# A change to a kernel

A Trainium2 kernel in raw Bass. Each change is traced through the code before it is run; then its result is given, and at the end why.

## The inputs

From the reference program:

~~~python
D_MODEL = 2048
BATCH = 1
SEQ = 256
DEPTH = 1
Q_BLOCK = 128
ROPE_THETA = 10000.0
NORM_EPS = 1e-6
MLA_HEADS = 8
MLA_NOPE_DIM = 128
MLA_ROPE_DIM = 64
MLA_V_DIM = 128
MLA_Q_LORA = 512
MLA_KV_LORA = 256
MLA_OUT = MLA_HEADS * MLA_V_DIM
DIFF_HEADS = 4
DIFF_HEAD_DIM = 128
DIFF_V_DIM = 2 * DIFF_HEAD_DIM
DIFF_W = DIFF_HEADS * 2 * DIFF_HEAD_DIM
DIFF_OUT = DIFF_HEADS * DIFF_V_DIM
MIX_WIDTH = MLA_OUT + DIFF_OUT
IN_SPLITS = (MLA_Q_LORA, MLA_KV_LORA, MLA_ROPE_DIM, DIFF_W, DIFF_W, DIFF_W)
IN_WIDTH = sum(IN_SPLITS)
MEM_TOKENS = 256
X_HEADS = 4
X_HEAD_DIM = 128
X_WIDTH = X_HEADS * X_HEAD_DIM
FFN_HIDDEN = int(math.ceil(8 * D_MODEL / 3 / 256) * 256)
PLE_DIM = 256
HEAD_DIM = 128
ATTN_HEADS = 8
RET_HEADS = 8
ATTN_WIDTH = ATTN_HEADS * HEAD_DIM
RET_WIDTH = RET_HEADS * HEAD_DIM
MIX_WIDTH_2 = ATTN_WIDTH + RET_WIDTH
IN_COLS = 3 * ATTN_WIDTH + 4 * RET_WIDTH
D_FF = -(-(8 * D_MODEL) // (3 * 256)) * 256
MOBA_BLOCK = 256
MOBA_TOPK = 3
MOBA_Q_CHUNK = 32
def setup_inputs(seed=0):
    out = dict(first_inputs(seed))
    for name, value in second_inputs(seed + 1).items():
        if name != "x":
            out[name + "_2"] = value
    return out
def setup_inputs(seed=0):
    import zlib
    import numpy as np
    out = dict(_drawn_inputs(seed))
    spreads = {}
    factors = {'g_q_lat': 8.0,
     'g_kv_lat': 8.0,
     'g_diff_sub': 3.783,
     'g_xattn': 8.0,
     'g_mem': 8.0,
     'g_ffn': 3.384,
     'q_norm_2': 8.0,
     'k_norm_2': 8.0,
     'g_ret_2': 2.997,
     'g_ple_2': 22.25,
     'b_ple_gate_2': 200.0}
    for name, (base, spread) in spreads.items():
        noise = np.random.default_rng([zlib.crc32(name.encode()), seed]).standard_normal(out[name].shape)
        drawn = base * np.exp(spread * noise) if base else spread * noise
        out[name] = __import__('jax').numpy.asarray(drawn.astype(out[name].dtype))
    for name, factor in factors.items():
        out[name] = (out[name] * factor).astype(out[name].dtype)
    return out
~~~

## The kernel

This version passes the check below. Parts that the changes do not touch are left out, as marked.

~~~python
from contextlib import ExitStack, contextmanager
import numpy as np
import concourse.bass as bass
from concourse import mybir
F32 = mybir.dt.float32
F32R = mybir.dt.float32r
I32 = mybir.dt.int32
ALU = mybir.AluOpType
ACT = mybir.ActivationFunctionType
AX = mybir.AxisListType
P = 128
T = 256
TT = T // P
# ... lines 14 to 16 left out
NB = CB * P
UK = 2
UE = UK * NB
# ... lines 20 to 27 left out
assert sum(GROUPS) * NB == HID and max(GROUPS) * CB <= KC
# ... lines 29 to 33 left out
NBD = D // NB
VECTORS = (("g_mix", KC), ("g_q_lat", Q_LAT // P), ("g_kv_lat", KV_LAT // P), ("g_xattn", KC), ("g_mem", KC),
           ("g_ffn", KC), ("g_mix_2", KC), ("g_ffn_2", KC), ("g_ple_2", KC), ("g_ret_2", R_H), ("g_diff_sub", 2),
# ... lines 37 to 54 left out
U_IN = (Q_LAT + 3 * 1024) // NB * (KC // UK) + U_KV
# ... lines 56 to 58 left out
U_RES = D // NB * (KC // UK)
U_XO = D // NB * (CB // UK)
U_MLP = 2 * sum(GROUPS) * (KC // UK) + sum(D // NB * g * CB // UK for g in GROUPS)
U_IN2 = 14 * (KC // UK)
U_PLE = D // NB * (PLE // P // UK)
# ... lines 64 to 111 left out
SPLIT = ("mla", "cross", "moba")
def two_blocks(nc: bass.Bass, stream, mem_in, mem_tok, x_in, x_tok, p_in, decay_in, vectors, rows_in,
               head_rows, consts, tables, positions, out):
    with ExitStack() as ctx:
        def sb(name, shape, dt=F32):
            return ctx.enter_context(nc.sbuf_tensor(name, shape, dt))
        def sem(name):
            return ctx.enter_context(nc.semaphore(name))
        raw = sb("raw", [P, RING, UE])
        w_hi = sb("w_hi", [P, RING, UE], F32R)
        w_lo = sb("w_lo", [P, RING, UE], F32R)
        x = sb("x", [P, KC * T])
        norm_hi = sb("norm_hi", [P, KC * T], F32R)
        norm_lo = sb("norm_lo", [P, KC * T], F32R)
        mix_hi = sb("mix_hi", [P, KC * T], F32R)
        mix_lo = sb("mix_lo", [P, KC * T], F32R)
        heads = sb("heads", [P, 14 * BCOLS])
        tmp_a = sb("tmp_a", [P, BCOLS])
        tmp_b = sb("tmp_b", [P, BCOLS])
        tmp_c = sb("tmp_c", [P, BCOLS])
        tmp_d = sb("tmp_d", [P, BCOLS])
        tab = sb("tab", [P, 4 * T])
        vec = sb("vec", [P, VN])
        con = sb("con", [P, C_N])
        ones = sb("ones", [P, P])
        gain_rows = sb("gain_rows", [P, 2 * P])
        pos = sb("pos", [P, 2 * TT])
        r_head = sb("r_head", [P, 2, 4 * TT])
        r_tok = sb("r_tok", [P, 6, TT])
        ssq = sb("ssq", [P, 2, TT * NBD])
        lat_sq = sb("lat_sq", [P, 2, TT])
        head_sq = sb("head_sq", [P, 2, 4 * TT])
        lam = sb("lam", [P, 4])
        row_stats = sb("row_stats", [P, 6, 4])
        nmax, rowsum = row_stats[:, 0:3, :], row_stats[:, 3:6, :]
        acc = ctx.enter_context(nc.psum_tensor("acc", [P, 2, BCOLS], F32))
        pt = ctx.enter_context(nc.psum_tensor("pt", [P, 2, 2 * T], F32))
# ... lines 149 to 154 stand in the diff
        mem_landed = [sem(f"mem_landed{i}") for i in range(NBD + 2)]
        mem_tok_landed = sem("mem_tok_landed")
        decay_landed = [sem(f"decay_landed{i}") for i in range(2)]
        p_landed = sem("p_landed")
        vec_landed = sem("vec_landed")
        con_landed = sem("con_landed")
        gains_landed = sem("gains_landed")
        tab_landed = sem("tab_landed")
        ones_ready = sem("ones_ready")
        out_stored = sem("out_stored")
        w_hi_ready = sem("w_hi_ready")
        first_half_ready = sem("first_half_ready")
        first_half_landed = sem("first_half_landed")
        raw_read = sem("raw_read")
        w_used = sem("w_used")
        block_taken = sem("block_taken")
        block_turned = sem("block_turned")
        hidden_turned = sem("hidden_turned")
        x_turned = sem("x_turned")
        rows_turned = sem("rows_turned")
        kept_turned = sem("kept_turned")
        final_ready = sem("final_ready")
        mean_ready = sem("mean_ready")
        rows_ready = sem("rows_ready")
        squares_ready = sem("squares_ready")
        sums_done = sem("sums_done")
        root_ready = sem("root_ready")
        hi_ready = sem("hi_ready")
        kept_scaled = sem("kept_scaled")
        keys_scaled = sem("keys_scaled")
        keys_turned = sem("keys_turned")
        operand_ready = sem("operand_ready")
        rope_ready = sem("rope_ready")
        func_ready = sem("func_ready")
        heads_ready = sem("heads_ready")
        queries_ready = sem("queries_ready")
        first_queries = sem("first_queries")
# ... lines 192 to 211 left out
        def x_of(b):
            return x[:, :].rearrange("p (t d) -> p t d", t=TT)[:, :, b * NB:(b + 1) * NB]
        def tile_of(t, i):
            return t[:, i * NB:(i + 1) * NB]
        def by_tile(ap):
            return ap.rearrange("p (t n) -> p t n", t=TT)
        def row_of(first, b):
            row = heads[:, first * T + b * NB:first * T + (b + 1) * NB]
            return row.rearrange("p (o n) -> p o n", o=1).broadcast_to([P, TT, NB])
# ... lines 221 to 249 left out
        r_col, r_final, r_cross, r_lat, r_mem, r_square = (r_tok[:, i, :] for i in range(6))
# ... lines 251 to 257 left out
        NU = KC // UK
        Y, G_ROW, B_ROW, GAINED = RK, RG, 16, RQ
        cos_q, sin_q, cos_k, sin_k = (heads[:, (GAINED + i) * T:(GAINED + i + 1) * T] for i in range(4))
# ... lines 261 to 265 left out
        def _(sp):
# ... lines 267 to 274 left out
            load_mem(0)
            sp.dma_start(raw[:, 0, 0:NB], first_unit[:, 0:NB]).then_inc(first_half_landed, 16)
            load_mem(1)
            sp.dma_start(raw[:, 0, NB:], first_unit[:, NB:]).then_inc(raw_landed[0], 16)
            load(1, 1)
            load_mem(2)
            load(2, 2)
            load(3, 3)
            load_mem(3)
            for r in range(RING, 2 * RING):
                sp.wait_ge(raw_read, r - RING + 1)
                load(r, r - RING)
                if r % 2:
                    load_mem(4 + (r - RING) // 2)
            with sp.Fori(1, UNITS // RING - 1) as i:
                for s in range(RING):
                    sp.wait_ge(raw_read, i * RING + (s + 1))
                    load(i * RING + (RING + s), s)
            for r in range(UNITS // RING * RING, UNITS):
                sp.wait_ge(raw_read, r - RING + 1)
                load(r, r % RING)
            for b in range(NBD - 1):
                sp.wait_ge(out_ready, b + 1)
                sp.dma_start(out.rearrange("p (t d) -> p t d", t=TT)[:, :, b * NB:(b + 1) * NB], x_of(b))\
                    .then_inc(out_stored, 16)
            for t in range(TT):
                sp.wait_ge(out_ready, NBD + t)
                sp.dma_start(out[:, (t + 1) * D - NB:(t + 1) * D], x[:, (t + 1) * D - NB:(t + 1) * D])\
                    .then_inc(out_stored, 16)
            sp.wait_ge(out_stored, 16 * (NBD - 1 + TT))
        @block.gpsimd
        def _(pool):
            pool.wait_ge(mem_landed[2], 16)
            pool.dma_start(con[:, :], consts).then_inc(con_landed, 16)
            pool.dma_start(pos[:, TT:].bitcast(I32), positions).then_inc(con_landed, 16)
            pool.wait_ge(mem_landed[NBD + 1], 16)
# ... lines 311 to 318 stand in the diff
                pool.wait_ge(squares_ready, NBD + part * (2 + NBD // 2))
                pool.dma_start(x[:, half:], mem_tok[:, part * half:(part + 1) * half]).then_inc(mem_tok_landed, 16)
            pool.wait_ge(trans_done, MLA_H)
            pool.dma_start(x[:, :], x_tok).then_inc(x_tok_landed, 16)
            pool.wait_ge(rows_turned, N_ROTATED)
            pool.dma_start(tab[:, :], tables).then_inc(tab_landed, 16)
            def load_row(first, row, landed):
                pool.dma_start(heads[:, first * T:first * T + D],
                               rows_in[row:row + 1].broadcast_to([P, D])).then_inc(landed, 16)
            pool.wait_ge(head_split, MLA_H + X_H)
            load_row(G_ROW, ROWS.index("g_final"), final_landed)
            for half in range(2):
                pool.wait_ge(scores_done, N_MOBA + 4 * (half + 1))
                for i, first in enumerate((AQ, AK)):
                    pool.dma_start(chunks(heads, first + half * CB), block_of(decay_in, 2 * i + half))                        .then_inc(decay_landed[half], 16)
            pool.wait_ge(head_split, nth(len(JOBS), SPLIT))
            pool.dma_start(tab[:, 0:2 * T], p_in).then_inc(p_landed, 16)
            load_row(B_ROW, ROWS.index("b_ple_gate_2"), bias_landed)
        @block.tensor
        def _(pe):
            units, blocks, operands, evicts, rotated = (Tally() for _ in range(5))
            job = [0]
            norm, mix = (norm_hi, norm_lo), (mix_hi, mix_lo)
            def one_block(n_units, act, k0=0, token_major=False, need=None, mid=None, width=NB, per=UK,
                          part=None, back=0, halves=False):
                mids = mid or {}
                act_hi, act_lo = act
                part = part or range(n_units)
                if part[0] == 0:
                    blocks.add()
                    if blocks.fixed > 2:
                        pe.wait_ge(block_taken, blocks.value(2))
                    last_scored = [n for n in SCORED if SCORED[n] == blocks.fixed - 1]
                    if last_scored:
                        scores_read(last_scored[-1])
                slot = (blocks.fixed - 1 - back) % 2
                for ki in part:
                    units.add()
                    s = (units.fixed - 1) % RING
                    def passes(pairs, first, kks=range(min(per, KC - ki * per))):
                        for c in range(TT if token_major else CB):
                            for kk in kks:
                                k = k0 + ki * per + kk
                                clear = first and ki == 0 and kk == 0 and (token_major or c % 2 == 0)
                                for i, (w, a) in enumerate(pairs):
                                    if token_major:
                                        last = pe.matmul(acc[:, slot, c * NB:c * NB + width],
# ... lines 366 to 368 left out
                                    else:
                                        last = pe.matmul(acc[:, slot, c * T:(c + 1) * T],
                                                         w[:, s, kk * NB + c * P:kk * NB + (c + 1) * P],
# ... lines 372 to 382 left out
                    pe.wait_ge(raw_read, units.value())
# ... lines 384 to 387 left out
            def last_units(act):
                act_hi, act_lo = act
                slot, first = (blocks.fixed - 1) % 2, units.fixed
                for t in range(TT):
                    for u in range(2):
                        s = (first + u) % RING
                        if t == 0:
                            units.add()
                            pe.wait_ge(w_hi_ready, units.value())
                            pe.wait_ge(raw_read, units.value())
                        for kk in range(UK):
                            k = (NU - 2 + u) * UK + kk
                            for w, a in ((w_hi, act_hi), (w_hi, act_lo), (w_lo, act_hi)):
                                last = pe.matmul(acc[:, slot, t * NB:(t + 1) * NB],
                                                 a[:, k * T + t * P:k * T + (t + 1) * P],
                                                 w[:, s, kk * NB:(kk + 1) * NB], start=False, stop=u == 1,
# ... lines 404 to 434 left out
            def of_block(block):
                return lambda c, t: block[:, t * NB + c * P:t * NB + (c + 1) * P]
            def turn_x(b):
                return lambda: turn(lambda c, t: x_of(b)[:, t, c * P:(c + 1) * P])
# ... lines 439 to 584 left out
            def cross(need, behind):
# ... lines 586 to 589 left out
                def passes(ki, pairs, chunks_, clear):
                    for c in chunks_:
                        for kk in range(UK):
                            k = ki * UK + kk
                            for i, (w, a) in enumerate(pairs):
                                last = pe.matmul(acc[:, slot, c * T:(c + 1) * T],
                                                 w[:, (first + ki) % RING, kk * NB + c * P:kk * NB + (c + 1) * P],
# ... lines 597 to 600 left out
                def unit(ki, chunks_=range(CB)):
# ... lines 602 to 604 left out
                    pe.wait_ge(raw_read, first + ki + 1)
# ... lines 606 to 703 left out
        def _(act):
# ... lines 705 to 723 left out
            def during(n, at=None):
                for i in range(n):
                    split(1)
                    if at and i in at:
                        at[i]()
# ... lines 729 to 742 left out
            def turned_hi(b, name):
                act.wait_ge(block_turned, turned.add())
                hi_gained(both_pt, norm_hi, b, name)
# ... lines 746 to 761 left out
            def block_squares(dst, junk, parts, width, scale=None):
# ... lines 763 to 765 left out
                for t in range(TT):
                    for i in range(parts):
                        at = t * NB + i * width
# ... lines 769 to 772 left out
            def column_root(r):
                act.wait_ge(mean_ready, norms.add())
                act.activation(r, r, ACT.Sqrt).then_inc(root_ready, 1)
            def output(name, at):
                def squares(b):
                    wait_taken()
                    token_squares(x_of(b), 0, b, tmp_a)
                during(2 * NU, {**at, 11: lambda: squares(0), 15: lambda: squares(1)})
                for b in range(2, NBD):
                    during(NU, {0: lambda: x_hi_turned(0, name, tmp_d) if b == 2 else None,
                                5: lambda: x_hi_turned(b - 1, name)})
                    squares(b)
            def gate():
# ... lines 786 to 788 left out
                for t in range(TT):
                    last = act.activation(tile_of(tmp_d, t), tile_of(src, t), ACT.Sigmoid, scale=r_col[:, t:t + 1])
                last.then_inc(func_ready, 1)
            def mlp(name, next_name, at, final=False, beside=None):
# ... lines 793 to 799 left out
                for g, n in enumerate(GROUPS):
                    nd = n * CB // UK
                    if g == 0:
                        during(2 * NU - 3, at)
# ... lines 804 to 823 left out
                    for b in range(2 if n < CB else 0, NBD):
# ... lines 825 to 834 left out
                        if last:
                            wait_taken()
                            token_squares(x_of(b), 0, b, tmp_a)
# ... lines 838 to 865 left out
                dst = tmp_c[:, n % 2 * 2 * T:(n % 2 + 1) * 2 * T]
                if kind == "moba":
                    act.activation(dst[:, 0:T], pt[:, n % 2, 0:T], ACT.Copy)
                    last = act.activation(dst[:, T + P:], pt[:, n % 2, T + P:], ACT.Copy)
                else:
                    last = act.activation(dst, pt[:, n % 2, :], ACT.Copy)
                last.then_inc(probsT_ready, 1)
            def keep(n):
                kind, h = JOBS[n]
                act.wait_ge(head_done, n + 1)
                if kind in KEPT:
                    kept, junk, n_chunks = (DQ + 2 * h, DK + 2 * h, 2) if kind == "diff" else (RQ + h, RK + h, 1)
                    width = n_chunks * P
                    act.activation(chunks(heads, kept, n_chunks), po[:, n % 2, 0:TT * width], ACT.Copy)
                    for t in range(TT):
                        per = DIFF_H // 2 if kind == "diff" else R_H // 2
                        at = h % per * TT + t
                        last = act.activation(chunks(heads, junk, n_chunks)[:, t * width:(t + 1) * width],
                                              po[:, n % 2, t * width:(t + 1) * width], ACT.Square,
                                              accum_out=head_sq[:, h // per, at:at + 1])
                    last.then_inc(kept_ready, 1)
                else:
                    act.activation(chunks(mix_hi, h, 1), po[:, n % 2, 0:T], ACT.Copy).then_inc(hi_ready, 1)
            def load_table(func):
                act.activation(r_head[:, 0, 0:1], ones[:, 0:1], func)
            act.dma_start(vec[:, 0:VN], vectors).then_inc(vec_landed, 16)
            act.wait_ge(ones_ready, 1)
            load_table(ACT.Copy)
            act.wait_ge(vec_landed, 16)
            def mem_hi(i):
                at, end = MEM_PARTS[i]
                act.wait_ge(mem_landed[i], 16)
                for c in range(at, end):
                    last = act.activation(chunks(mix_hi, c, 1), chunks(heads, MEM_IN + c, 1), ACT.Copy,
                                          scale=gain("g_mem", c))
                last.then_inc(hi_ready, 1)
            def x_hi(b):
# ... lines 903 to 909 stand in the diff
                token_squares(by_tile(chunks(x, MEM_TOK + b % 2 * CB)), 1, b, block_of(heads, DK // CB + b))
            def junk_of(b):
                return block_of(heads, MV // CB + b) if b < 3 else tmp_d
            mem_hi(0)
            act.wait_ge(first_half_landed, 16)
            act.activation(w_hi[:, 0, 0:NB], raw[:, 0, 0:NB], ACT.Copy).then_inc(first_half_ready, 1)
            mem_hi(1)
            act.activation(w_hi[:, 0, NB:], take_raw()[:, NB:], ACT.Copy).then_inc(w_hi_ready, 1)
            units.add()
            split(1)
            for i, n in enumerate((2, 2, 1)):
                mem_hi(2 + i)
                split(n)
            wait_rows()
            act.activation(lam[:, 2:4], lam[:, 2:4], ACT.Exp).then_inc(func_ready, 1)
            split(2)
            mem_hi(5)
            wait_rows()
            act.activation(tmp_c[:, SINES], tmp_c[:, SINES], ACT.Sin).then_inc(func_ready, 1)
            split(2)
            for b in range(NBD):
                x_hi(b)
                split(1)
            split(3)
            for b in range(NBD):
                x_squares(b)
                split(1)
            split(1)
            column_root(r_col)
            split(4)
            wait_rows()
            taken.add(2)
            block_squares(lat_sq[:, 0, :], tmp_d, 1, Q_LAT, r_col)
            split(1)
            column_root(r_lat)
            split(3)
            act.wait_ge(block_turned, turned.add())
            hi_gained(both_pt, mix_hi, 0, "g_q_lat")
            split(2)
            block_squares(lat_sq[:, 1, :], tmp_d, 1, KV_LAT, r_col)
            split(1)
            column_root(r_lat)
# ... lines 952 to 972 left out
            during(NU, {0: lambda: mem_squares(0), 1: lambda: evicted(QR), 2: lambda: mem_squares(1),
                        3: lambda: exps_of(0), 7: lambda: copies_of(0)})
            during(NU, {2: lambda: mem_squares(2), 3: lambda: exps_of(2), 4: lambda: keep_of(0),
                        5: lambda: mem_squares(3), 7: lambda: copies_of(2)})
            during(NU, {2: lambda: column_root(r_mem), 3: lambda: exps_of(4),
                        4: lambda: keep_of(2), 7: lambda: copies_of(4)})
            during(NU, {3: lambda: exps_of(6), 4: lambda: keep_of(4),
                        7: lambda: copies_of(6)})
            n = MLA_H
            during(NU, {2: lambda: exps(n), 3: lambda: keep_of(n - 2),
                        5: lambda: exps(n + 1)})
            during(NU, {1: lambda: (copies_of(n), exps(n + 2)), 4: lambda: (exps(n + 3), keep_of(n)),
                        7: lambda: column_root(r_head[:, 0, 0:4])})
            output("g_xattn", {0: lambda: copies_of(n + 2), 2: lambda: keep_of(n + 2),
                               3: lambda: (kept_hi(8, "g_diff_sub", (0, 1, 0, 1)),
                                           column_root(r_head[:, 1, 0:4])),
                               6: lambda: kept_hi(12, "g_diff_sub", (0, 1, 0, 1))})
            split(2)
            turned_hi(NBD - 1, "g_xattn")
            split(2)
            column_root(r_col)
            split(1)
            load_table(ACT.Exp)
            split(1)
            n = N_CROSS
            exps(n)
            exps(n + 1)
            act.wait_ge(w_used, units.value(RING - 2))
            act.activation(chunks(heads, XQ + 2, 2), acc[:, taken.fixed % 2, 2 * T:], ACT.Copy)\
                .then_inc(queries_ready, 1)
            taken.add()
            copy_transposed(n)
            copy_transposed(n + 1)
            split(1)
            exps(n + 2)
            exps(n + 3)
            keep(n)
            keep(n + 1)
            copy_transposed(n + 2)
            copy_transposed(n + 3)
            split(1)
            keep(n + 2)
            keep(n + 3)
            for b in range(NBD):
                split(CB // UK)
                if 0 < b < NBD - 1:
                    turned_hi(b - 1, "g_ffn")
                wait_taken()
                token_squares(x_of(b), 0, b, tmp_d)
            mlp("g_ffn", "g_mix_2", {2: lambda: x_hi_turned(2, "g_ffn"), 3: lambda: column_root(r_col),
                                     6: lambda: x_hi_turned(3, "g_ffn", tmp_b)}, True)
            def head_squares():
# ... lines 1025 to 1031 stand in the diff
            during(NU)
            during(NU)
            n = N_MOBA
            during(NU, {3: lambda: exps_of(n), 7: lambda: copies_of(n)})
            for b in range(3):
                n = N_MOBA + 2 * (b + 1)
                during(NU, {3: lambda: exps_of(n), 4: lambda: keep_of(n - 2),
                            7: lambda: copies_of(n)})
            n = N_RET
            during(NU, {2: lambda: keep_of(n - 2)})
            during(NU, {3: lambda: keep_of(n), 5: lambda: keep_of(n + 2), 7: lambda: column_root(r_head[:, 0, :])})
            taken.add(8)
            during(NU, {3: lambda: keep_of(n + 4), 5: lambda: keep_of(n + 6), 6: gate,
                        7: lambda: column_root(r_head[:, 1, :])})
            during(NU, {5: lambda: kept_hi(8, "g_ret_2", range(4), tmp_c), 6: gate})
            output("g_ffn_2", {5: lambda: kept_hi(12, "g_ret_2", range(4, 8), tmp_c)})
            def embedding_hi():
                act.wait_ge(p_landed, 16)
                act.activation(mix_hi[:, 0:2 * T], tab[:, 0:2 * T], ACT.Copy).then_inc(hi_ready, 1)
            mlp("g_ffn_2", "g_ple_2", {3: lambda: column_root(r_col), 4: lambda: x_hi_turned(3, "g_ffn_2")},
                beside=embedding_hi)
            for b in range(NBD):
                split(1)
                act.wait_ge(w_used, units.value(RING))
                act.activation(block_of(heads, PP // CB + b), acc[:, taken.fixed % 2, :], ACT.Copy)\
                    .then_inc(block_taken, 1)
                taken.add()
            column_root(r_col)
            for b in range(NBD - 1):
                if b:
                    split(NU)
                else:
                    split(2)
                    x_hi_turned(NBD - 1, "g_ple_2")
                    split(NU - 2)
                wait_taken()
                act.activation(tmp_b[:, :], tmp_a[:, :], ACT.Sigmoid).then_inc(func_ready, 1)
# ... lines 1069 to 1074 left out
        def _(dve):
# ... lines 1076 to 1083 left out
            def split(n):
                for _ in range(n):
# ... lines 1086 to 1090 left out
                    dve.tensor_tensor(w_lo[:, s, :], src, w_hi[:, s, :].bitcast(F32), ALU.subtract)\
                        .then_inc(raw_read, 1)
            def during(n, at=None):
                for i in range(n):
                    split(1)
                    if at and i in at:
                        at[i]()
# ... lines 1098 to 1111 left out
            def take_token_major(n_units, first, width, b, r):
                src = block_end(n_units)
                for t in range(TT):
                    at = first * T + t * width + b * NB
                    last = dve.tensor_scalar(heads[:, at:at + NB], src[:, t * NB:(t + 1) * NB],
                                             r[:, t:t + 1], None, ALU.mult)
                took(last)
            def take_values(n_units, first, width, b):
                src = block_end(n_units)
                for t in range(TT):
                    at = first * T + t * width + b * NB
                    last = dve.tensor_copy(heads[:, at:at + NB], src[:, t * NB:(t + 1) * NB])
                took(last)
            def take_added(n_units, b):
                src = block_end(n_units)
                took(dve.tensor_tensor(x_of(b), x_of(b), by_tile(src), ALU.add))
            def take_times(n_units, dst, other):
                src = block_end(n_units)
                for t in range(TT):
                    last = dve.scalar_tensor_tensor(out=tile_of(dst, t), in0=tile_of(src, t), scalar=r_col[:, t:t + 1],
                                                    in1=tile_of(other, t), op0=ALU.mult, op1=ALU.mult)
                took(last)
            def column_mean(r, which):
                dve.wait_ge(squares_ready, squared.fixed)
                link(dve.tensor_reduce(r, ssq[:, which, :].rearrange("p (t b) -> p t b", t=TT), AX.X, ALU.add))
                dve.tensor_scalar(r, r, 1.0 / D, EPS, ALU.mult, ALU.add).then_inc(mean_ready, 1)
            def turned_low(b, name):
                low_gained(both_pt, (norm_hi, norm_lo), b, name)
            def column_norm(name, n_units):
                split(2)
                column_mean(r_col, 0)
                split(1)
                turned_low(NBD - 1, name)
                split(2)
                column_inverse(r_col)
# ... lines 1147 to 1169 left out
            def rotated_from(src, cos, sin, d, took_by=None):
# ... lines 1171 to 1173 left out
                cos, sin = (t.rearrange("p (t o d) -> p t o d", o=1, **by).broadcast_to([P, TT, NB // d, d])
# ... lines 1175 to 1209 left out
            def turn_x(b, quarter, dst=tmp_c):
                last = turn_quarters(dst[:, :], by_row(x_of(b)), (quarter,))
                if quarter == 3:
                    last.then_inc(x_turned, 1)
            def output(name, at):
# ... lines 1215 to 1217 left out
                during(2 * NU, {**at, 10: lambda: take(0, 12),
# ... lines 1219 to 1222 left out
                for b in range(2, NBD):
                    during(NU, {0: first_low if b == 2 else lambda: None,
# ... lines 1225 to 1230 left out
            def column_rows():
                column_inverse(r_col)
# ... lines 1233 to 1236 left out
            def mlp(name, next_name, at, final=False, beside=None):
# ... lines 1238 to 1246 left out
                for g, n in enumerate(GROUPS):
                    nd = n * CB // UK
                    if g == 0:
                        during(2 * NU - 3, at)
# ... lines 1251 to 1283 left out
                    for b in range(2 if n < CB else 0, NBD):
                        if b and last:
                            if final:
                                dve.wait_ge(final_ready, b)
                            rows_ = by_tile(block_of(heads, Y // CB + b - 1)) if final else x_of(b - 1)
# ... lines 1289 to 1307 left out
                        if last and final:
                            if b == 0:
                                dve.wait_ge(final_landed, 16)
                            dve.tensor_tensor(by_tile(block_of(heads, Y // CB + b)), x_of(b), row_of(G_ROW, b),
# ... lines 1312 to 1450 left out
            column_mean(r_col, 0)
            split(1)
            column_inverse(r_col)
# ... lines 1454 to 1456 left out
            for t in range(TT):
                r = r_col[:, t:t + 1]
# ... lines 1459 to 1474 left out
            link(dve.tensor_tensor(r_lat, r_lat, r_col, ALU.mult))
# ... lines 1476 to 1482 left out
            for t in range(TT):
                last = dve.tensor_scalar(key[:, t * ROPE:(t + 1) * ROPE], src[:, t * NB + KV_LAT:t * NB + KV_W],
                                         r_col[:, t:t + 1], None, ALU.mult)
# ... lines 1486 to 1500 left out
            link(dve.tensor_tensor(r_lat, r_lat, r_col, ALU.mult))
            for t in range(TT):
                last = dve.tensor_scalar(tmp_b[:, t * NB:t * NB + KV_LAT], src[:, t * NB:t * NB + KV_LAT],
# ... lines 1504 to 1522 left out
            def mem_mean():
                squared.add(NBD)
                column_mean(r_mem, 1)
# ... lines 1526 to 1531 left out
                column_inverse(r_mem)
                scale_memory(XK).then_inc(keys_scaled, 1)
            def turn_keys(quarter):
                if quarter == 0:
                    dve.wait_ge(keys_scaled, 1)
                last = turn_quarters(chunks(heads, XK_T), by_row(by_tile(chunks(heads, XK))), (quarter,))
                if quarter == 3:
                    last.then_inc(keys_turned, 1)
            def rotate_wide():
                rotate(NU, cos_w, sin_w)
            def maxima_of(n):
                maxima(n)
                maxima(n + 1)
            def normalise_of(n):
                normalise(n)
                normalise(n + 1)
            def split_heads(n):
                split_head(n)
                split_head(n + 1)
            def first_turn(first):
                turn_rows(first, range(2))
            def second_turn(first):
                turn_rows(first, range(2, 4))
            during(NU, {3: lambda: maxima_of(0), 5: lambda: normalise_of(0), 6: rotate_wide, 7: lambda: first_turn(DQ)})
            during(NU, {0: lambda: second_turn(DQ), 1: lambda: maxima_of(2), 4: lambda: normalise_of(2),
                        5: lambda: split_heads(0), 6: rotate_wide, 7: lambda: first_turn(DQ + CB)})
            during(NU, {0: lambda: (mem_mean(), second_turn(DQ + CB)), 1: lambda: maxima_of(4),
                        4: lambda: normalise_of(4), 5: lambda: split_heads(2), 6: rotate_wide,
                        7: lambda: (scale_keys(), first_turn(DK))})
            during(NU, {0: lambda: second_turn(DK), 1: lambda: maxima_of(6), 4: lambda: normalise_of(6),
                        5: lambda: split_heads(4), 6: rotate_wide, 7: lambda: first_turn(DK + CB)})
            n = MLA_H
            during(NU, {0: lambda: second_turn(DK + CB), 1: lambda: maxima(n), 3: lambda: split_heads(n - 2),
                        4: lambda: maxima(n + 1),
                        5: lambda: normalise(n), 6: lambda: take_token_major(NU, DV, 8 * P, 0, r_col),
                        7: lambda: normalise(n + 1)})
# ... lines 1568 to 1574 stand in the diff
                               9: lambda: scale_memory(XV)})
            column_norm("g_xattn", NU - 2)
            dve.tensor_scalar(r_cross, r_col, SCALE["cross"], None, ALU.mult)
            dve.wait_ge(first_queries, 1)
            ends.add(NU)
            taken.add()
            took(dve.tensor_copy(chunks(heads, XQ, 2), acc[:, (taken.fixed - 1) % 2, 0:2 * T]))
            n = N_CROSS
            maxima(n)
            maxima(n + 1)
            normalise(n)
            normalise(n + 1)
            split(1)
            maxima(n + 2)
            maxima(n + 3)
            normalise(n + 2)
            normalise(n + 3)
            split_head(n)
            split_head(n + 1)
            split(2)
            split_head(n + 2)
            split_head(n + 3)
            for b in range(NBD):
                split(CB // UK - 1)
                take_added(CB // UK, b)
                squared.add()
                if b == NBD - 1:
                    turn_x(2, 1)
                split(1)
                if 0 < b < NBD - 1:
                    turned_low(b - 1, "g_ffn")
                if b == 2:
                    turn_x(2, 0)
            def gained_tables():
                dve.wait_ge(tab_landed, 16)
                dve.wait_ge(gains_landed, 16)
                for i, (cos, sin) in enumerate(((cos_q, sin_q), (cos_k, sin_k))):
# ... lines 1612 to 1618 left out
            mlp("g_ffn", "g_mix_2", {0: lambda: turn_x(2, 2), 1: lambda: (turn_x(2, 3), column_mean(r_col, 0)),
                                     2: lambda: turn_x(3, 0, tmp_b),
                                     3: lambda: (turned_x_low(2, "g_ffn"), turn_x(3, 1, tmp_b)),
                                     4: lambda: (column_rows(), turn_x(3, 2, tmp_b)), 5: lambda: turn_x(3, 3, tmp_b),
                                     7: lambda: turned_x_low(3, "g_ffn", tmp_b), 9: gained_tables}, True)
            def by_heads(r):
                return r.rearrange("p (t o) -> p t o", o=1).broadcast_to([P, TT, 4])
            r_heads, sq_heads = (t.rearrange("p (t h) -> p t h", h=4) for t in (r_head[:, 0, :], head_sq[:, 0, :]))
            def final_inverse():
                column_inverse(r_final)
                link(dve.tensor_reduce(r_col, ssq[:, 1, :].rearrange("p (t b) -> p t b", t=TT), AX.X, ALU.add))
                for _ in range(2):
                    link(dve.tensor_tensor(r_col, r_col, r_final, ALU.mult))
                dve.tensor_scalar(r_col, r_col, 1.0 / D, EPS, ALU.mult, ALU.add).then_inc(mean_ready, 1)
            def mix_inverse():
                column_inverse(r_col)
                link(dve.tensor_tensor(r_col, r_col, r_final, ALU.mult))
                link(dve.tensor_tensor(r_square, r_col, r_col, ALU.mult))
                for t in range(TT):
                    for table in (cos_r, sin_r):
                        at = table[:, t * P:(t + 1) * P]
                        last = dve.tensor_scalar(at, at, r_col[:, t:t + 1], None, ALU.mult)
                link(last)
            def token_head_mean():
                dve.wait_ge(squares_ready, squared.add())
                link(dve.tensor_tensor(r_heads, sq_heads, by_heads(r_square), ALU.mult))
                dve.tensor_scalar(r_head[:, 0, :], r_head[:, 0, :], 1.0 / P, EPS, ALU.mult, ALU.add)\
                    .then_inc(mean_ready, 1)
            def rotate_normed(cos, sin):
                column_inverse(r_head[:, 0, :])
                link(dve.tensor_tensor(r_heads, r_heads, by_heads(r_col), ALU.mult))
                src = block_end(NU)
                r = r_head[:, 0, :].rearrange("p (i o) -> p i o", o=1).broadcast_to([P, 4 * TT, P])
                took(dve.tensor_tensor(tmp_c[:, :].rearrange("p (i d) -> p i d", d=P),
                                       src.rearrange("p (i d) -> p i d", d=P), r, ALU.mult))
                rotated_from(tmp_c[:, :], cos, sin, P)
            def final_rows(t):
                for i in range(NBD):
                    dve.tensor_scalar(x_of(i)[:, t, :], tile_of(block_of(heads, Y // CB + i), t), r_final[:, t:t + 1],
# ... lines 1658 to 1665 stand in the diff
                during(NU, {**by_quarter(first), 6: token_head_mean, 7: lambda: rotate_normed(*tables_)})
            during(NU, {**by_quarter(AK + CB), 6: lambda: take_token_major(NU, AV, 8 * P, 0, r_col),
                        7: lambda: final_rows(0)})
            during(NU, {6: lambda: take_token_major(NU, AV, 8 * P, 1, r_col), 7: lambda: final_rows(1)})
            n = N_MOBA
            during(NU, {3: lambda: maxima_of(n), 5: lambda: normalise_of(n), 6: rotate_ret,
                        7: lambda: first_turn(RQ)})
            for n in range(N_MOBA + 2, N_RET, 2):
                first = RQ + (n - N_MOBA) // 2 * CB
                during(NU, {0: lambda: second_turn(first - CB), 1: lambda: maxima_of(n), 4: lambda: normalise_of(n),
                            5: lambda: split_heads(n - 2), 6: rotate_ret, 7: lambda: first_turn(first)})
            n = N_RET
            during(NU, {0: lambda: second_turn(RK + CB), 3: lambda: split_heads(n - 2), 6: lambda: take_token_major(NU, RV, 8 * P, 0, r_col)})
            during(NU, {1: lambda: maxima_of(n), 3: lambda: maxima_of(n + 2),
                        6: lambda: (take_token_major(NU, RV, 8 * P, 1, r_col),
                                    head_mean(P, EPS, DIFF_H + R_H // 2, 0))})
            during(NU, {0: lambda: ret_norm(0), 1: lambda: maxima_of(n + 4), 3: lambda: maxima_of(n + 6),
                        6: lambda: (head_mean(P, EPS, DIFF_H + R_H, 1), gate(chunks(heads, RG)))})
            during(NU, {0: lambda: (ret_gate(0), ret_norm(1)),
                        **{1 + i: lambda i=i: turn_kept(i) for i in range(4)},
                        6: lambda: kept_low(8, "g_ret_2", range(4), tmp_c),
                        7: lambda: (gate(chunks(heads, RG + CB)), ret_gate(1))})
            output("g_ffn_2", {**{i: lambda i=i: turn_kept(i, 1) for i in range(4)},
                               6: lambda: kept_low(12, "g_ret_2", range(4, 8), tmp_c)})
            def embedding_low():
                low(mix_lo[:, 0:2 * T], tab[:, 0:2 * T], mix_hi[:, 0:2 * T])
            mlp("g_ffn_2", "g_ple_2", {0: lambda: turn_x(3, 0), 1: lambda: (column_mean(r_col, 0), turn_x(3, 1)),
                                       2: lambda: turn_x(3, 2), 3: lambda: turn_x(3, 3), 4: column_rows,
                                       5: lambda: turned_x_low(3, "g_ffn_2")}, beside=embedding_low)
            column_mean(r_col, 0)
            ends.add(NBD)
            taken.add(NBD)
            for b in range(NBD):
                split(1)
                turned = turn_quarters(tmp_c[:, :], by_row(x_of(NBD - 1)), (b,))
            turned.then_inc(x_turned, 1)
            split(1)
            column_inverse(r_col)
# ... lines 1704 to 1706 left out
            def biased(src, b, t):
                return dve.scalar_tensor_tensor(out=tile_of(tmp_a, t), in0=tile_of(src, t), scalar=r_col[:, t:t + 1],
                                                in1=tile_of(heads[:, B_ROW * T:B_ROW * T + D], b), op0=ALU.mult,
                                                op1=ALU.add)
            for b in range(NBD - 1):
# ... lines 1712 to 1718 left out
                dve.tensor_tensor(x_of(b), x_of(b), by_tile(tmp_b[:, :]), ALU.add).then_inc(out_ready, 1)
# ... lines 1720 to 1729 left out
            def last_added(t):
                dve.wait_ge(dve_done, own.value())
                dve.tensor_tensor(x_of(b)[:, t, :], x_of(b)[:, t, :], tile_of(tmp_b, t), ALU.add)\
# ... lines 1733 to 1740 left out
def weight_units(w, columns=None):
# ... lines 1742 to 1744 left out
    return w.reshape(k // P // UK, UK, P, n // NB, NB).transpose(3, 0, 2, 1, 4).reshape(-1, P, UE)
# ... lines 1746 to 1751 left out
def by_block(a):
    t, f = a.shape
    return a.reshape(t // P, P, f // NB, NB).transpose(1, 2, 0, 3).reshape(P, -1)
# ... lines 1755 to 1760 left out
def mlp_units(gate, up, down, cuts):
    parts, b0 = [], 0
    for n in GROUPS:
        g = weight_units(gate[:, b0 * NB:(b0 + n) * NB]).reshape(n, -1, P, UE)
        u = weight_units(up[:, b0 * NB:(b0 + n) * NB]).reshape(n, -1, P, UE)
        parts += two_in_parts(g[0], u[0], cuts) if b0 == 0 else [g[0], u[0]]
        parts += [part for pair in zip(g[1:], u[1:]) for part in pair]
        d = weight_units(down[b0 * NB:(b0 + n) * NB]).reshape(NBD, -1, P, UE)
# ... lines 1769 to 1821 left out
def kernel(**inputs):
# ... lines 1823 to 1825 left out
    arrays = {
        "stream": stream_of(a), "mem_in": chunked(a["mem"][0]), "mem_tok": by_block(a["mem"][0]),
        "x_in": chunked(a["x"][0]), "x_tok": by_token(a["x"][0]), "p_in": chunked(a["p_2"][0, 0]), "decay_in": decays(),
# ... lines 1829 to 1841 left out
~~~

## The check

Each version is built for the chip and then run in the instruction-level simulator with its race detector on. The run must end, and the outputs must be finite and agree with the reference within bounds. A version can fail by a data race, a semaphore race, a deadlock, NaN or inf, wrong values, a read of memory that it has not written, or a refusal by the build. The simulator fills memory that was never written with NaN and refuses most reads of bytes that still belong to an earlier tile.

## Change 1, to the kernel above

~~~diff
--- before.py
+++ after.py
@@ -149,6 +149,7 @@
         po = ctx.enter_context(nc.psum_tensor("po", [P, 2, 2 * T], F32))
         raw_landed = [sem(f"raw_landed{i}") for i in range(RING)]
         x_tok_landed = sem("x_tok_landed")
+        x_rows_landed = [sem(f"x_rows_landed{i}") for i in range(NBD)]
         final_landed = sem("final_landed")
         bias_landed = sem("bias_landed")
         x_landed = [sem(f"x_landed{i}") for i in range(NBD)]
@@ -311,8 +312,10 @@
             for b in range(NBD):
                 pool.wait_ge(raw_read, 2 * (b + 1))
                 pool.dma_start(block_of(heads, X_IN // CB + b), block_of(x_in, b)).then_inc(x_landed[b], 16)
-            pool.wait_ge(raw_read, 2 * (NBD + 2))
-            pool.dma_start(x[:, :], x_tok).then_inc(x_tok_landed, 16)
+            tok_by_block = x_tok.rearrange("p (t d) -> p t d", t=TT)
+            for b in range(NBD):
+                pool.wait_ge(raw_read, 2 * (NBD + 2 + b))
+                pool.dma_start(x_of(b), tok_by_block[:, :, b * NB:(b + 1) * NB]).then_inc(x_rows_landed[b], 16)
             pool.dma_start(gain_rows[:, :], head_rows.broadcast_to([P, 2 * P])).then_inc(gains_landed, 16)
             half = KC // 2 * T
             for part in range(2):
@@ -903,7 +906,7 @@
                 act.wait_ge(x_landed[b], 16)
                 hi_gained(block_of(heads, X_IN // CB + b), norm_hi, b, "g_mix")
             def x_squares(b):
-                act.wait_ge(x_tok_landed, 16)
+                act.wait_ge(x_rows_landed[b], 16)
                 token_squares(x_of(b), 0, b, junk_of(b))
             def mem_squares(b):
                 act.wait_ge(mem_tok_landed, 16 * (b // 2 + 1))
@@ -1025,7 +1028,7 @@
                 block_squares(head_sq[:, 0, :], tmp_b, 4, P)
             def head_root():
                 column_root(r_head[:, 0, :])
-            during(NU, {1: lambda: column_root(r_final), 2: lambda: (turned_hi(NBD - 1, "g_mix_2"), column_root(r_col)),
+            during(NU, {1: lambda: column_root(r_final), 2: lambda: turned_hi(NBD - 1, "g_mix_2"), 3: lambda: column_root(r_col),
                         6: head_squares, 7: head_root})
             for b in range(3):
                 during(NU, {6: head_squares, 7: head_root})
@@ -1568,7 +1571,7 @@
             during(NU, {1: lambda: maxima(n + 2), 3: lambda: normalise(n + 2), 4: lambda: maxima(n + 3),
                         6: lambda: (normalise(n + 3), take_token_major(NU, DV, 8 * P, 1, r_col)),
                         7: lambda: head_mean(2 * P, EPS_DIFF, DIFF_H // 2, 0, 4)})
-            dve.wait_ge(x_tok_landed, 2 * 16)
+            dve.wait_ge(x_tok_landed, 16)
             output("g_xattn", {0: lambda: diff_scale(0), 1: lambda: turn_keys(0), 2: lambda: turn_keys(1),
                                5: lambda: turn_keys(2), 6: lambda: turn_keys(3), 3: lambda: head_mean(2 * P, EPS_DIFF, DIFF_H, 1, 4),
                                4: lambda: (diff_scale(1), kept_low(8, "g_diff_sub", (0, 1, 0, 1))), 7: lambda: kept_low(12, "g_diff_sub", (0, 1, 0, 1)),
@@ -1658,8 +1661,8 @@
                                       None, ALU.mult)
             def rotate_ret():
                 rotate(NU, cos_r, sin_r)
-            during(NU, {1: lambda: column_mean(r_final, 0), 2: final_inverse, 3: lambda: (turned_low(NBD - 1, "g_mix_2"), mix_inverse()),
-                        6: token_head_mean, 7: lambda: rotate_normed(cos_q, sin_q)})
+            during(NU, {1: lambda: column_mean(r_final, 0), 2: lambda: (turned_low(NBD - 1, "g_mix_2"), final_inverse()),
+                        4: mix_inverse, 6: token_head_mean, 7: lambda: rotate_normed(cos_q, sin_q)})
             def by_quarter(first):
                 return {i: lambda i=i: turn_rows(first, (i,)) for i in range(4)}
             for first, tables_ in ((AQ, (cos_q, sin_q)), (AQ + CB, (cos_k, sin_k)), (AK, (cos_k, sin_k))):
~~~

### Trace

1. The diff in order.
- Hunk 1: adds `x_rows_landed`, NBD = 2048/512 = 4 semaphores.
- Hunk 2: on the gpsimd queue, one `x` load from `x_tok` (at `raw_read` 12) becomes four loads into `x_of(b)`, each with its own `raw_read` wait and semaphore.
- Hunk 3: `x_squares(b)` on ScalarE waits on `x_rows_landed[b]`.
- Hunk 4: on ScalarE, `column_root(r_col)` moves from step 2 to step 3 of the first `g_mix_2` block.
- Hunk 5: VectorE's wait on `x_tok_landed` falls from 32 to 16.
- Hunk 6: on VectorE, `turned_low(NBD - 1, "g_mix_2")` moves from step 3 to step 2, ahead of `final_inverse`, and `mix_inverse` moves from 3 to 4.

2. Shapes of the new loads. `tok_by_block` views [128, 4096] as [128, 2, 2048], and the slice for b is [128, 2, 512]. `x_of(b)` rearranges `x` with the same `t=TT` and the same column slice, giving [128, 2, 512]. For b = 0 the columns are 0..511 of each token tile; for b = 3 they are 1536..2047. The four together cover all 4096 columns once. Partitions stay in dim 0, the last dim is contiguous, and no cast takes place. The store to `out` uses the same form. The operands are legal and place the same bytes as the single load did.

3. Does each reader of the first `x` wait for its own bytes? `x_squares(b)` waits `x_rows_landed[b] >= 16` and then calls `token_squares(x_of(b), ...)`, which takes only block b. Each semaphore receives one DMA's 16. The Trainium skill's DMA page says only the full 16 shows that everything has landed, and that DMAs in flight should not share a semaphore. Four semaphores meet both points, even if load 3 lands before load 0.

4. Write-after-write on `x`. The next gpsimd writer is `x[:, half:]` with half = 2048, which covers token tile 1 of all four blocks. Queue order alone would not order these DMAs. That write waits `squares_ready >= NBD + 0` = 4. ScalarE posts the squares after its four waits on `x_rows_landed[0..3]`, so a count of 4 implies that all four loads landed and were read. The second part waits for 8, as before. The third writer, `x_tok` to the whole of `x`, comes later on the same queue, so it also stands behind `squares_ready` 4. The first loads are closed off from every later writer.

5. Could the later `raw_read` waits form a cycle? They are 2*(6+b): 12, 14, 16, 18. The preceding `x_in` loads wait 2, 4, 6, 8. ScalarE's units before `x_squares(0)` are 1 + 1 + 5 (2, 2, 1) + 2 + 2 = 11, then 4 in the `x_hi` loop = 15, then `split(3)` = 18. Before `x_squares(3)` they are 21. So the high halves of 18 units are written before ScalarE waits for any block.

6. VectorE must also reach unit 18 without the squares. Its first consumer of them is `column_mean(r_col, 0)`, then `split(1)` and `column_inverse(r_col)`; the unit count before it stands in left-out lines. RING follows from the prologue: `load(3,3)` ends the first fill, and two odd r give `load_mem(4)` and `load_mem(5)`, so RING = 4. Loading unit 21 (r = 20) waits `raw_read` 17. ScalarE consumes unit 21 before the fourth square, so in the passing kernel VectorE must already reach at least 17 before squares 4. On ScalarE the matching `column_root(r_col)` follows 18 + 4 + 1 = 23 units, so with one VectorE `split(1)` after the mean, about 22 precede it. The exact number is unprinted, but 18 lies inside that reading.

7. Could TensorE stall VectorE before unit 18? Unit 18 reuses slot 1, which needs unit 14 consumed. ScalarE's `taken.add(2)` ahead of the latent squares at unit 27 indicates two blocks (16 units) before the third. Those are fed by `mem_hi`, not by token squares. The x operands come from `x_hi`, whose `x_landed` loads precede the new loop. No printed dependency leads back to `x_rows_landed`.

8. Is the delayed `gain_rows` load read early? Its printed reader is `gained_tables`, which waits `gains_landed` 16 much later. The `tab`, final-gain and decay loads were already queued behind `squares_ready` 8, which comes well after `raw_read` 18, so the new waits add nothing for them.

9. `x_tok_landed`. Its increments are now the single reload's 16. Before, the count of 32 meant both loads. `dve.wait_ge(x_tok_landed, 16)` can only be met by the reload, and the old first increment is gone. No other printed wait names this semaphore; the following `take_added` in `output` is the first printed VectorE update of the residual. A leftover 32 in unseen lines would hang, but none is printed.

10. Mean and root counts after hunks 4 and 6. VectorE posts `mean_ready` for `r_final` at step 1 and for `r_col` inside `final_inverse` at step 2. ScalarE takes `column_root(r_final)` at step 1 and `column_root(r_col)` at step 3. VectorE then inverts `r_final` at 2 and `r_col` at 4. The order r_final, r_col is preserved on both sides, so the tallies pair up.

11. Does the earlier `turned_low` deadlock? At step 2 both engines have split three units. ScalarE waits `block_turned`, then writes `norm_hi`; `turned_low` needs that high half. Formerly ScalarE also stood at this wait before its fourth split, and VectorE cannot split unit 4 without ScalarE's high half. TensorE's transpose was therefore already reachable with three splits. Could the transpose need `final_inverse`? The block turned is Y, written as `x_of(b)` times `G_ROW`, before any r_final scaling. After `turned_low`, `final_inverse` waits only the step 1 root. ScalarE meanwhile splits unit 4 and waits for its mean. VectorE needs ScalarE's root only at step 4, and ScalarE gives it at step 3. The chain runs forward.

12. Data around the move. `turned_low` reads `pt` and `norm_hi` and writes `norm_lo`; `final_inverse` touches `r_final`, `r_col` and `ssq`, so they are disjoint. `mix_inverse` makes `r_square` and scaled `cos_r`/`sin_r`. The first printed consumers are `token_head_mean` at 6 and `rotate_normed` at 7, both after step 4. ScalarE's `head_squares` at 6 takes no `r_col` scale. Its in-place square root on `r_col` is bracketed by `mean_ready` and `root_ready`.

13. Weighing. No fault is found in printed lines. The riskiest new access is the group of four partial loads into `x`, later overwritten by `mem_tok`; `squares_ready >= 4`, posted behind the four `x_rows_landed` waits, closes it. The remaining uncertainty is VectorE's hidden split count before its first mean, and any hidden wait on `x_tok_landed`. The forecast is a pass.

Verdict before the run: it passes the check (chance of passing: 87 in 100).

### Result

The version passed the check. It also gave the right result on a Trainium2 chip.

## Why change 1 passed

A near version failed with a semaphore race:

~~~text
SemaphoreRace: Activation (I-11363) waits for semaphore $104 x_tok_landed >= 16, which can be met by Pool (I-144) (incremented it to 16) and also by Pool (I-146) (incremented it to 32): on hardware the wait may pass after either.
~~~

From that version to this one:

~~~diff
--- before.py
+++ after.py
@@ -150,4 +150,5 @@
         raw_landed = [sem(f"raw_landed{i}") for i in range(RING)]
         x_tok_landed = sem("x_tok_landed")
+        x_rows_landed = [sem(f"x_rows_landed{i}") for i in range(NBD)]
         final_landed = sem("final_landed")
         bias_landed = sem("bias_landed")
@@ -315,5 +316,5 @@
             for b in range(NBD):
                 pool.wait_ge(raw_read, 2 * (NBD + 2 + b))
-                pool.dma_start(x_of(b), tok_by_block[:, :, b * NB:(b + 1) * NB]).then_inc(x_tok_landed, 16)
+                pool.dma_start(x_of(b), tok_by_block[:, :, b * NB:(b + 1) * NB]).then_inc(x_rows_landed[b], 16)
             pool.dma_start(gain_rows[:, :], head_rows.broadcast_to([P, 2 * P])).then_inc(gains_landed, 16)
             half = KC // 2 * T
@@ -906,5 +907,5 @@
                 hi_gained(block_of(heads, X_IN // CB + b), norm_hi, b, "g_mix")
             def x_squares(b):
-                act.wait_ge(x_tok_landed, 16 * (b + 1))
+                act.wait_ge(x_rows_landed[b], 16)
                 token_squares(x_of(b), 0, b, junk_of(b))
             def mem_squares(b):
@@ -1571,5 +1572,5 @@
                         6: lambda: (normalise(n + 3), take_token_major(NU, DV, 8 * P, 1, r_col)),
                         7: lambda: head_mean(2 * P, EPS_DIFF, DIFF_H // 2, 0, 4)})
-            dve.wait_ge(x_tok_landed, (NBD + 1) * 16)
+            dve.wait_ge(x_tok_landed, 16)
             output("g_xattn", {0: lambda: diff_scale(0), 1: lambda: turn_keys(0), 2: lambda: turn_keys(1),
                                5: lambda: turn_keys(2), 6: lambda: turn_keys(3), 3: lambda: head_mean(2 * P, EPS_DIFF, DIFF_H, 1, 4),
~~~

Splitting the `x_tok` load puts four DMAs on the Pool queue, with nothing between them that waits for a landing. The easiest break is `x_squares(b)` passing on another block's completion. Here `act.wait_ge(x_rows_landed[b], 16)` can be met only by the load that fills `x_of(b)`.

The near version put all four on `x_tok_landed` and waited `16 * (b + 1)`. The message names the wait for 16 and two increments, Pool I-144 (to 16) and I-146 (to 32). These are likely the loads of blocks 0 and 1. The rule for a semaphore that only DMAs increment is that an increment which a wait did not count must be ordered after the wait or after the increments that it counted; here the second load's increment is ordered after neither. The DMA page gives the hardware reason: DMAs finish independently across engines, so in-flight transfers sharing a semaphore can fill each other's count. `raw_read` waits between the loads order issue, not landing.

With the rows moved away, only the later reload increments `x_tok_landed`, so VectorE's wait falls to 16. The `mem_tok` overwrite stays behind `squares_ready` 4.

The new `raw_read` 18 wait also closes. ScalarE reaches `column_root(r_col)` after 23 units; loading the last needs `raw_read` 19. VectorE has only `split(1)` between `column_mean` and `column_inverse`, which presumably waits for that root, so it splits at least 18 units before needing the squares.

The trace in hindsight. Step 3 decided it: one semaphore per load, 16 each, one reader per block. Step 9 gives the matching wait of 16.

Step 6 left VectorE's count at "about 22" and "unprinted". A firm bound was available: loading unit 23 (r = 22) waits `raw_read` 19, and one split follows the mean, so at least 18 precede it, if `column_inverse` waits for the root. Step 7's block counts were a guess, and steps 4, 11 and 12 lean on left-out helper bodies. The pass settles the doubts about a cycle through `raw_read` 18 and a hidden wait for 32 on `x_tok_landed`, and shows the moved `g_mix_2` steps complete; the separate chip run gave the right result.

To carry over. When one DMA is split into several in flight with a separate wait for each part, check that each part has its own semaphore and that every wait on the old semaphore is recounted. Check too that any new issue wait can be met before the consumer blocks on the data.
